# A change to a kernel

A Trainium2 kernel in raw Bass. Each change is traced through the code before it is run; then its result is given, and at the end why.

## The inputs

From the reference program:

~~~python
D_MODEL = 1024
BATCH = 1
SEQ = 128
DEPTH = 2
DEC_BATCH = 1
DEC_SEQ = 128
PAST_LEN = 128
GRID_W = 64
N_EVEN = (DEPTH + 1) // 2
N_ODD = DEPTH // 2
N_DIR = 2
HY_W = D_MODEL // 2
HY_ORDER = 2
HY_BANDS = 16
HY_EMB = 1 + 2 * HY_BANDS
HY_FF = 64
ML_W = D_MODEL // 2
ML_HEADS = 4
ML_HD = ML_W // ML_HEADS
ML_CHUNK = 64
EVEN_IN = 3 * HY_W + 4 * ML_W + N_DIR * 2 * ML_HEADS
ATT_HEADS = 16
ATT_HD = D_MODEL // ATT_HEADS
ATT_KV = 4
ATT_G = ATT_HEADS // ATT_KV
WINDOW = 128
QBLOCK = 128
ROPE_BASE = 10000.0
ODD_IN = (ATT_HEADS + 2 * ATT_KV) * ATT_HD
D_FF = 2816
N_EXPERTS = 8
TOP_K = 2
EPS = 1e-6
NEG = -1e30
kernel_name = "hyena_mlstm_swa_moe_diffusion_step"
~~~

The reference program's inputs, by name, type and shape:

~~~text
x_prompt: float32 [1, 128, 1024]
x_sample: float32 [1, 128, 1024]
state_C: float32 [1, 1, 2, 4, 128, 128]
state_n: float32 [1, 1, 2, 4, 128]
state_m: float32 [1, 1, 2, 4]
cache_k: float32 [1, 1, 4, 128, 64]
cache_v: float32 [1, 1, 4, 128, 64]
c: float32 [1, 1024]
c_ctx: float32 [1024]
norm1_g: float32 [2, 1024]
norm2_g: float32 [2, 1024]
w_ada: float32 [2, 1024, 6144]
b_ada: float32 [2, 6144]
ev_w_in: float32 [1, 1024, 3600]
ev_conv: float32 [1, 3, 1536]
hy_w1: float32 [1, 33, 64]
hy_b1: float32 [1, 64]
hy_w2: float32 [1, 64, 64]
hy_b2: float32 [1, 64]
hy_w3: float32 [1, 64, 2048]
hy_freq: float32 [1, 2, 64]
hy_d: float32 [1, 2, 512]
ml_b_gate: float32 [1, 2, 2, 4]
ml_norm_g: float32 [1, 4, 128]
ev_w_out: float32 [1, 1024, 1024]
ff_w1: float32 [1, 1024, 2816]
ff_w3: float32 [1, 1024, 2816]
ff_w2: float32 [1, 2816, 1024]
at_w_qkv: float32 [1, 1024, 1536]
at_q_g: float32 [1, 64]
at_k_g: float32 [1, 64]
at_sink: float32 [1, 16]
at_w_out: float32 [1, 1024, 1024]
moe_w_router: float32 [1, 1024, 8]
moe_b_router: float32 [1, 8]
moe_w1: float32 [1, 8, 1024, 2816]
moe_w3: float32 [1, 8, 1024, 2816]
moe_w2: float32 [1, 8, 2816, 1024]
~~~

## The kernel

This version passes the check below. Parts that the changes do not touch are left out, as marked.

~~~python
from contextlib import ExitStack
import concourse.bass as bass
import numpy as np
from concourse import mybir
# ... lines 5 to 10 stand in the diff
D = 1024
KD = D // P
G = 2
T = 128
HW = 512
# ... lines 16 to 18 left out
FF = 2816
NE = 8
QH, KV, AHD = 16, 4, 64
# ... lines 22 to 29 stand in the diff
RND = float(1.5 * 2 ** 23)
CONST_COLS = {}
def _columns():
    at = 0
# ... lines 34 to 41 left out
def constants():
    c = np.zeros((P, NCONST), np.float64)
    def put(name, a):
        at, n = CONST_COLS[name]
# ... lines 46 to 91 left out
def trunk(nc, a, o):
    with ExitStack() as ctx:
        ctx.enter_context(nc.allow_non_contiguous_dma(reason="vectors of at most 4 KB into columns"))
        def sb(name, shape, dt=F32):
            return ctx.enter_context(nc.sbuf_tensor(name, shape, dt))
# ... lines 97 to 109 stand in the diff
        modc = sb("modc", [P, 2, 6, KD, G])
        ngc = sb("ngc", [P, 4, KD])
        sca = sb("sca", [P, 4, KD, G])
# ... lines 113 to 122 left out
        hyw1 = sb("hyw1", [33, 64])
        nst = sb("nst", [P, 16])
# ... lines 125 to 130 stand in the diff
        ident = C("ident")
        def ar(at, n):
            return arena[:, at:at + n]
# ... lines 134 to 162 left out
        cv = ar(9728, 256)
        Pb = [ar(9984, 1536), ar(11520, 1536)]
# ... lines 165 to 177 stand in the diff
        slot = [sem(f"slot{i}_filled") for i in range(RING)]
        tile_used = sem("tile_used")
# ... lines 180 to 214 left out
        hT_a = sem("hT_by_act")
        hT_d = sem("hT_by_dve")
# ... lines 217 to 246 left out
        gbm = sem("gate_broadcast_made")
        gbt = sem("gate_broadcast_taken")
# ... lines 249 to 269 left out
        r_ok = sem("router_tables")
        hr_mm = sem("token_rows_turned")
# ... lines 272 to 284 stand in the diff
        w_in = a["ev_w_in"][0]
        def kmaj(w, c0, n=TW):
            return w[:, c0:c0 + n].rearrange("(k p) n -> p k n", p=P)
        base_q, base_v, base_o, base_g = 3 * HW, 3 * HW + 2 * HW, 3 * HW + 3 * HW, 3 * HW + 4 * HW
        stream = [kmaj(a["w_ada"][0], TW * i) for i in range(24)]
        stream += [kmaj(w_in, base_g, 16)]
        stream += [kmaj(w_in, base_q + TW * i) for i in range(4)]
        stream += [kmaj(w_in, base_v + TW * i) for i in range(2)]
        stream += [kmaj(w_in, base_o + TW * i) for i in range(2)]
# ... lines 294 to 326 stand in the diff
        def _(sp):
            for n, src in enumerate(stream):
# ... lines 329 to 351 stand in the diff
        @block.gpsimd
        def _(pool):
# ... lines 354 to 395 left out
        def _(eng):
            sc = nc.scalar
            n_chain = [0]
            def link(ins):
                n_chain[0] += 1
                ins.then_inc(act, 1)
                eng.wait_ge(act, n_chain[0])
# ... lines 403 to 409 left out
            def stage_row(i):
# ... lines 411 to 413 left out
                sc.copy(stage[:, i % 2, :], bank[ada_bank(i)][0:2, 0:TW]).then_inc(ada_stg, 1)
            def norm_root(i):
# ... lines 416 to 422 left out
                sc.activation(rt[:, 2 * i:2 * i + 2], ssq[:, 2 * i:2 * i + 2], ACT.Sqrt, bias=C("eps"),
                              scale=1.0 / D).then_inc(n_rt, 1)
            def take_turned(s, norm):
                for half in range(2):
                    eng.wait_ge(turned, 4 * s + half + 1)
# ... lines 428 to 430 left out
                    for j in range(4):
                        k = 4 * half + j
                        src = bank[4 + half][:, P * j:P * j + P]
# ... lines 434 to 440 left out
                    ins.then_inc(hT_a, 1)
            def gate_rows_out(s):
# ... lines 443 to 454 stand in the diff
                    n = 0 if i == 5 else 1
                    eng.wait_ge(f_arg, n + 1)
                    sc.activation(sinb[0:64, 4 + n, :], sinb[0:64, 3, :], ACT.Sin).then_inc(f_sin, 1)
# ... lines 458 to 462 left out
                if i >= 18:
                    q = i - 18
                    eng.wait_ge(f_spec, q + 1)
                    sc.copy(spec[:, q // 3, q % 3, :], bank[4 + q % 2][:, :]).then_inc(f_spt, 1)
# ... lines 467 to 469 left out
            def take_proj(j, fn):
                eng.wait_ge(tile_used, (IN0 + j if j < 15 else QKV0 + j - 15) + 1)
# ... lines 472 to 523 left out
            for d in range(NDIR):
                eng.wait_ge(cs_ok, d + 1)
                sc.copy(cout[:, d, :], bank[4 + d][:, :]).then_inc(cs_t, 1)
            sc.copy(sml[:, 240:248], bank[3][:, 288:296]).then_inc(cs_t, 1)
            eng.wait_ge(hs_q, 1)
            sc.activation(sml[:, 40:48], sml[:, 32:40], ACT.Sqrt, bias=C("eps"), scale=1.0 / HD).then_inc(hs_r, 1)
# ... lines 530 to 533 left out
            for i in range(36, 48):
                stage_row(i)
# ... lines 536 to 546 stand in the diff
            for i in range(6):
                take_proj(15 + i, cols_of(qkv, TW * i))
# ... lines 549 to 563 left out
            for v in range(KV):
# ... lines 565 to 568 left out
                for i in range(12):
                    part, h = i // 4, i % 4
                    at = 8 * v + 4 * (part > 0) + h
# ... lines 572 to 581 left out
            sc.activation(rw[:, 16:32], rw[:, 16:32], ACT.Exp).then_inc(r_e, 1)
            for q in range(4):
# ... lines 584 to 620 stand in the diff
        @block.vector
        def _(eng):
            v_ = nc.vector
            n_chain = [0]
            def link(ins):
                n_chain[0] += 1
                ins.then_inc(dve, 1)
                eng.wait_ge(dve, n_chain[0])
# ... lines 629 to 696 left out
            def gate_source(s):
                l, part = s // 2, 2 + 3 * (s % 2)
                for g in range(G):
                    ins = v_.tensor_copy(Gb[:, g, :].rearrange("p (k n) -> p k n", k=KD),
                                         bc(modc[:, l, part, :, g], P))
                ins.then_inc(gbs, 1)
# ... lines 703 to 823 left out
            for r in range(2):
                A, B, Dd = spec[:, r, 0, :], spec[:, r, 1, :], spec[:, r, 2, :]
                for g in range(G):
# ... lines 827 to 836 left out
                    v_.tensor_tensor(t_[:, 2, :], t_[:, 2, :], t_[:, 3, :], ALU.add).then_inc(fz_ok, 1)
                for g in range(G):
                    eng.wait_ge(iz_mm, 2 * r + g + 1)
                    dst = xn[:, g, 0:HW] if r else u[:, g, 0:HW]
# ... lines 841 to 843 left out
            for g in range(G):
                eng.sem_inc(rows_ok, 1)
            take_turned(1, None)
            eng.wait_ge(iz_mm, 4)
# ... lines 848 to 867 stand in the diff
                link(v_.tensor_tensor(tmpf[:, q % 2, :], bank[4 + q][:, :], Gb[:, g, c], ALU.mult))
                link(v_.tensor_tensor(x[:, g, c], x[:, g, c], tmpf[:, q % 2, :], ALU.add))
            eng.sem_inc(resid, 1)
# ... lines 871 to 875 left out
            wide = ar(3072, 1280)
# ... lines 877 to 882 left out
            for g in range(G):
# ... lines 884 to 891 left out
                if g:
                    half = qkv[:, 1, 0:1280].rearrange("p (h a b n) -> p h a b n", a=2, b=2, n=16)
# ... lines 894 to 972 left out
            place = rw[:, 88:108].rearrange("p (g e) -> p g e", g=G)
# ... lines 974 to 993 left out
            eng.sem_inc(r_sel, 1)
# ... lines 995 to 1008 left out
            eng.sem_inc(y_a, 1)
            eng.sem_inc(y_d, 1)
# ... lines 1011 to 1055 stand in the diff
        @block.tensor
# ... lines 1057 to 1063 stand in the diff
                n = i if i < 24 else ADA1 + i - 24
                landed(n)
# ... lines 1066 to 1072 left out
                ins.then_inc(tile_used, 1)
            def ada_cols(i):
                l, at = i // 24, i % 24
# ... lines 1076 to 1081 left out
            for i in range(24):
# ... lines 1083 to 1087 left out
                if i == 3:
                    eng.wait_ge(ld_h, 16 * 6)
                    mm(bank[3][0:64, 0:P], hyw1[:], C("zt", 33), True, True).then_inc(f_mm, 1)
# ... lines 1091 to 1114 left out
            def turn_rows(s):
                for q in range(4):
                    g, half = q // 2, q % 2
# ... lines 1118 to 1123 left out
            def wait_hT(s):
                eng.wait_ge(hT_a, 2 * (s + 1))
                eng.wait_ge(hT_d, 2 * (s + 1))
            def rows_of(dst, n, width=TW, k8=None):
                for g in range(G):
                    for k in range(KD):
                        w = tile(n)[:, k, :] if k8 is None else k8[:, k, :]
                        ins = mm(dst[:, width * g:width * g + width], hT[:, k, T * g:T * g + T], w, k == 0, k == KD - 1)
                return ins
            def proj(j, n, kind):
# ... lines 1134 to 1137 left out
                if kind == "cols":
                    for h in range(2):
                        for k in range(KD):
# ... lines 1141 to 1147 stand in the diff
            eng.wait_ge(f_spt, 6)
            turn_rows(0)
# ... lines 1150 to 1239 left out
            for r in range(2):
                for g in range(G):
# ... lines 1242 to 1244 left out
                    mm(bank[5 + 2 * g][:, :], C("fsn"), u[:, g, 0:HW], True, True).then_inc(fz_mm, 1)
                    fill(36 + 6 * r + g)
                for g in range(G):
                    eng.wait_ge(fz_ok, 2 * r + g + 1)
                    mm(bank[1 + 2 * g][:, :], C("ic"), hyT[g][:, 0, :], True, False)
                    mm(bank[1 + 2 * g][:, :], C("is"), hyT[g][:, 2, :], False, True).then_inc(iz_mm, 1)
# ... lines 1251 to 1261 left out
            def out_proj(n0, s, w0):
                wait_hT(s)
                for i in range(4):
# ... lines 1265 to 1267 left out
                        eng.wait_ge(ro_t, n - 1)
                    rows_of(bank[n % 2], w0 + i).then_inc(tile_used, 1)
# ... lines 1270 to 1318 stand in the diff
                proj(15 + i, QKV0 + i, "rows")
            for q in range(4):
# ... lines 1321 to 1329 left out
            for q in range(3):
                for v in range(KV):
                    src = (kd[:, q, v] if q < 2 else ckd[:, v]).rearrange("p d n -> p (d n)")
# ... lines 1333 to 1379 left out
            rows_of(bank[0], None, NE, msm[:, 0:64].rearrange("p (k n) -> p k n", k=KD)).then_inc(r_mm, 1)
# ... lines 1381 to 1390 left out
            mm(bank[1][:, 8:16], ones[:, :], sel[:, 0, :], False, True)
            mm(bank[1][:, 16:24], ones[:, :], sel[:, 0, :], True, False)
# ... lines 1393 to 1463 stand in the diff
        "at_k_g", "at_sink", "at_w_out", "moe_w_router", "moe_b_router", "moe_w1", "moe_w3", "moe_w2"]
_OUTS = [("y_prompt", (1, T, D)), ("y_sample", (1, T, D)), ("C", (1, 1, NDIR, NH, HD, HD)), ("n", (1, 1, NDIR, NH, HD)),
         ("m", (1, 1, NDIR, NH)), ("k", (1, 1, KV, T, AHD)), ("v", (1, 1, KV, T, AHD))]
def kernel(**inputs):
# ... lines 1468 to 1470 left out
    arrays, ins, outs = {}, {}, {}
# ... lines 1472 to 1474 left out
        ins[name] = nc.dram_tensor(f"in_{name}", arr.shape, mybir.dt.from_np(arr.dtype), kind="ExternalInput").ap()
    for name, shape in _OUTS:
        outs[name] = nc.dram_tensor(f"out_{name}", shape, F32, kind="ExternalOutput").ap()
# ... lines 1478 to 1480 left out
~~~

## The check

Each version is built for the chip and then run in the instruction-level simulator with its race detector on. The run must end, and the outputs must be finite and agree with the reference within bounds. A version can fail by a data race, a semaphore race, a deadlock, NaN or inf, wrong values, a read of memory that it has not written, or a refusal by the build. The simulator fills memory that was never written with NaN and refuses most reads of bytes that still belong to an earlier tile.

## Change 1, to the kernel above

~~~diff
--- before.py
+++ after.py
@@ -5,6 +5,7 @@
 ALU = mybir.AluOpType
 ACT = mybir.ActivationFunctionType
 F32 = mybir.dt.float32
+F32R = mybir.dt.float32r
 I32 = mybir.dt.int32
 AX = mybir.AxisListType.X
 P = 128
@@ -22,8 +23,12 @@
 ROWS = 40
 TW = 256
 RING = 11
-NFT = FF // P
+RAW = 4
+SPL = 3
 NCH = FF // TW
+NFW = 3 * NCH
+HALFK = KD // 2
+XB = 4
 EPS = 1e-6
 NEG = -1e30
 TWO_PI = 2.0 * np.pi
@@ -97,13 +102,12 @@
         def sem(name):
             return ctx.enter_context(nc.semaphore(name))
         bank = [ctx.enter_context(nc.psum_tensor(f"bank{i}", [P, 512], F32)) for i in range(8)]
-        ring = sb("ring", [P, RING, 2048])
+        raw = sb("raw", [P, RAW, 2048])
         cst = sb("cst", [P, NCONST])
         x = sb("x", [P, G, D])
         hT = sb("hT", [P, KD, G * T])
         xn = sb("xn", [P, G, D])
         Gb = sb("Gb", [P, G, D])
-        arena = sb("arena", [P, 16896])
         stage = sb("stage", [2, 2, TW])
         condT = sb("condT", [P, KD, G])
         modb = sb("modb", [P, 2, 48])
@@ -125,6 +129,19 @@
         msm = sb("msm", [P, 96])
         mlx = sb("mlx", [ROWS, 2])
         flag = sb("flag", [1, 1], I32)
+        SPARE = (RING - RAW - 2 * SPL) * 2048
+        with nc.sbuf_tensor("raw_more", [P, RING - RAW, 2048], F32) as raw_more, \
+                nc.sbuf_tensor("arena", [P, 16896], F32) as arena:
+            pass
+        w_hi = sb("w_hi", [P, SPL, 2048], F32R)
+        w_lo = sb("w_lo", [P, SPL, 2048], F32R)
+        sb("spare", [P, SPARE])
+        x_hi = sb("x_hi", [P, KD, G * T], F32R)
+        x_lo = sb("x_lo", [P, KD, G * T], F32R)
+        sb("arena_low", [P, 12800 - 4096])
+        g_hi = sb("g_hi", [P, 2, TW], F32R)
+        g_lo = sb("g_lo", [P, 2, TW], F32R)
+        sb("arena_high", [P, 16896 - 12800 - 4 * TW])
         def C(name, rows=P):
             at, n = CONST_COLS[name]
             return cst[0:rows, at:at + n]
@@ -165,13 +182,12 @@
         PTb = [ar(13056, 1536), ar(14592, 1536)]
         qkg = ar(16128, 128)
         sinkb = ar(16256, 16)
-        xg = [ar(2048 * i, 2048).rearrange("p (k n) -> p k n", k=KD) for i in range(2)]
-        Psel = [ar(4096 + 512 * i, 512).rearrange("p (g n) -> p g n", g=G) for i in range(2)]
-        PselT = [ar(5120 + 512 * i, 512).rearrange("p (s n) -> p s n", s=2) for i in range(2)]
-        ys = ar(6144, 2048).rearrange("p (s n) -> p s n", s=2)
+        Psel = [ar(4096 + 256 * i, 256).rearrange("p (g n) -> p g n", g=G) for i in range(2)]
+        PselT = [ar(5120 + 256 * i, 256) for i in range(2)]
+        ys = ar(6144, 1024)
         acc = ar(8192, 2048).rearrange("p (g n) -> p g n", g=G)
         sa = [ar(10240 + 256 * i, 256) for i in range(2)]
-        gT = [ar(10752 + 256 * i, 256) for i in range(2)]
+        grow = [ar(10752 + 256 * i, 256) for i in range(2)]
         tmpf = ar(11264, 1024).rearrange("p (i n) -> p i n", i=2)
         rw = ar(12288, 512)
         tmpr = ar(14848, 1024).rearrange("p (i n) -> p i n", i=2)
@@ -272,13 +288,19 @@
         hr_t = sem("token_rows_taken")
         p_ok = sem("selector_built")
         gj = sem("gather_ready")
-        gj_t = sem("gather_taken")
+        gj_t = sem("selector_turned_taken")
+        x_h = sem("input_high_parts")
+        x_l = sem("input_low_parts")
         cb = sem("combine_ready")
         cb_t = sem("combine_taken")
-        h_mm = sem("even_hidden_ready")
+        hi_ok = sem("weight_high_parts")
+        lo_ok = sem("weight_low_parts")
+        split_used = sem("split_tile_used")
         h_sa = sem("hidden_silu")
         h_g = sem("hidden_gated")
-        h_w2 = sem("even_hidden_used")
+        h_t = sem("hidden_turned")
+        gh_ok = sem("hidden_high_parts")
+        gl_ok = sem("hidden_low_parts")
         y_a = sem("ffn_taken_by_act")
         y_d = sem("ffn_taken_by_dve")
         fin = sem("output_rows")
@@ -294,33 +316,55 @@
         stream += [kmaj(w_in, TW * i) for i in range(6)]
         stream += [kmaj(a["w_ada"][1], TW * i) for i in range(24)]
         stream += [kmaj(a["ev_w_out"][0], TW * i) for i in range(4)]
-        for c in range(NCH):
-            stream += [kmaj(a["ff_w1"][0], TW * c), kmaj(a["ff_w3"][0], TW * c),
-                       a["ff_w2"][0][TW * c:TW * c + TW, :].rearrange("(j p) n -> p j n", p=P)]
-        stream += [kmaj(a["at_w_qkv"][0], TW * i) for i in range(6)]
-        stream += [kmaj(a["at_w_out"][0], TW * i) for i in range(4)]
-        NPRE = len(stream)
-        assert NPRE % RING == 0 and (3 * NCH) % RING == 0
-        IN0, ADA1, WOUT, FF0 = 24, 39, 63, 67
-        QKV0, AOUT = FF0 + 3 * NCH, FF0 + 3 * NCH + 6
+        NA = len(stream)
+        late = [kmaj(a["at_w_qkv"][0], TW * i) for i in range(6)]
+        late += [kmaj(a["at_w_out"][0], TW * i) for i in range(4)]
+        IN0, ADA1, WOUT = 24, 39, 63
+        QKV0, AOUT = NA, NA + 6
+        GATHERS = NE + 1
+        MOE0 = NFW + len(late)
+        assert XB * NFW % RAW == 0 and XB * NFW % SPL == 0 and NFW % SPL == 0 and NE % XB == 0
+        def place_of(n):
+            if n < NA:
+                s, more = n % RING, 16 * (n // RING + 1)
+            else:
+                s, more = late_at(n - NA + NFW)
+            return (raw[:, s, :] if s < RAW else raw_more[:, s - RAW, :]), slot[s], more
+        def late_at(j):
+            s = j % RAW
+            return s, 16 * len(range(s, NA, RING)) + 32 * (j // RAW + 1)
         def tile(n, k=KD):
-            return ring[:, n % RING, :].rearrange("p (k n) -> p k n", k=k)
+            return place_of(n)[0].rearrange("p (k n) -> p k n", k=k)
         def ada_bank(i):
             return i % 2 if i < 24 else 0
-        FFN0 = (0, FF0, 0, FF0 % RING)
-        def expert_counts(p, par):
-            return (p * (2 * NCH) + NCH * (1 + par), p * (6 * NCH) + (NPRE + 3 * NCH * par),
-                    p * (2 * NFT) + NFT * (1 + par), 0)
-        def wait_hidden(eng, f, t):
-            if t % 2 == 0:
-                eng.wait_ge(h_mm, f[0] + (t // 2 + 1))
-            else:
-                eng.wait_ge(tile_used, f[1] + (3 * (t // 2) + 2))
-        def wait_down(eng, f, t):
-            if t % 2 == 0:
-                eng.wait_ge(h_w2, f[0] + (t // 2 + 1))
-            else:
-                eng.wait_ge(tile_used, f[1] + (3 * (t // 2) + 3))
+        FFN0 = (G, None, 0, 0, 0)
+        def expert(p, i, r):
+            e = r * NE + i
+            return (1, p, G * NCH + NCH * e, NFW * (1 + e), MOE0 + NFW * e)
+        def plus(p, step, n):
+            return n if p is None else p * step + n
+        def n_unit(f, c, g=0):
+            return plus(f[1], XB * NCH, f[2] + f[0] * c + g + 1)
+        def n_split(f, i):
+            return plus(f[1], XB * NFW, f[3] + i + 1)
+        def at_a(c):
+            return 3 * c - (c > 0)
+        def at_b(c):
+            return 3 * c + (c == 0)
+        def at_w(c):
+            return min(3 * c + 4, NFW - 1)
+        def order():
+            for c in range(NCH):
+                yield "A", c
+                yield "B", c
+                if c:
+                    yield "W", c - 1
+            yield "W", NCH - 1
+        for n_, (kind_, c_) in enumerate(order()):
+            assert n_ == {"A": at_a, "B": at_b, "W": at_w}[kind_](c_)
+        def unit_at(f, c, g):
+            b = g if f[0] == G else c % 2
+            return b, bank[b], bank[2 + g] if f[0] == G else bank[6 + b]
         STATE_STORES = 16 * (NDIR + 2)
         block = ctx.enter_context(nc.Block())
         @block.sync
@@ -329,23 +373,57 @@
                 if n >= RING:
                     sp.wait_ge(tile_used, n - RING + 1)
                 k, w = src.shape[1], src.shape[2]
-                sp.dma_start(ring[:, n % RING, 0:k * w].rearrange("p (k n) -> p k n", k=k), src
-                             ).then_inc(slot[n % RING], 16)
-            w1 = a["moe_w1"][0].rearrange("e (k p) n -> e p k n", p=P)
-            w3 = a["moe_w3"][0].rearrange("e (k p) n -> e p k n", p=P)
-            w2 = a["moe_w2"][0].rearrange("e (j p) n -> e p j n", p=P)
-            with sp.Fori(0, NE) as e:
-                for c in range(NCH):
-                    for i, w in enumerate((w1, w3, w2)):
-                        n = 3 * c + i
-                        sp.wait_ge(tile_used, e * (3 * NCH) + (NPRE + n - RING + 1))
-                        if i < 2:
-                            src = w[bass.ds(e, 1), :, :, TW * c:TW * c + TW]
-                            dst = tile(n)
-                        else:
-                            src = w[bass.ds(e, 1), :, 2 * c:2 * c + 2, :]
-                            dst = tile(n, 2)
-                        sp.dma_start(dst, src.rearrange("a p k n -> p (a k) n")).then_inc(slot[n % RING], 16)
+                dst, filled, _ = place_of(n)
+                sp.dma_start(dst[:, 0:k * w].rearrange("p (k n) -> p k n", k=k), src).then_inc(filled, 16)
+            def load(j, kind, c, w1, w3, w2):
+                s = j % RAW
+                cols_, rows_ = slice(TW * c, TW * c + TW), slice(HALFK * (kind == "B"), HALFK * (kind == "B") + HALFK)
+                if kind == "W":
+                    for i in range(2):
+                        sp.dma_start(raw[:, s, D * i:D * i + D], w2(2 * c + i)).then_inc(slot[s], 16)
+                else:
+                    t = raw[:, s, :].rearrange("p (k n) -> p k n", k=HALFK)
+                    sp.dma_start(t[:, :, 0:TW], w1(rows_, cols_)).then_inc(slot[s], 16)
+                    sp.dma_start(t[:, :, TW:2 * TW], w3(rows_, cols_)).then_inc(slot[s], 16)
+            w1 = a["ff_w1"][0].rearrange("(k p) n -> p k n", p=P)
+            w3 = a["ff_w3"][0].rearrange("(k p) n -> p k n", p=P)
+            w2 = a["ff_w2"][0].rearrange("(j p) n -> p j n", p=P)
+            for j, (kind, c) in enumerate(order()):
+                if j < RAW:
+                    sp.wait_ge(tile_used, range(j, NA, RING)[-1] + 1)
+                else:
+                    sp.wait_ge(lo_ok, j - RAW + 1)
+                load(j, kind, c, lambda r, n: w1[:, r, n], lambda r, n: w3[:, r, n], lambda i: w2[:, i, :])
+            for i, src in enumerate(late):
+                j = NFW + i
+                if i < RAW:
+                    sp.wait_ge(lo_ok, j - RAW + 1)
+                else:
+                    sp.wait_ge(tile_used, QKV0 + i - RAW + 1)
+                for h in range(2):
+                    t = raw[:, j % RAW, D * h:D * h + D].rearrange("p (k n) -> p k n", k=HALFK)
+                    sp.dma_start(t, src[:, HALFK * h:HALFK * h + HALFK, :]).then_inc(slot[j % RAW], 16)
+            e1 = a["moe_w1"][0].rearrange("e (k p) n -> e p k n", p=P)
+            e3 = a["moe_w3"][0].rearrange("e (k p) n -> e p k n", p=P)
+            e2 = a["moe_w2"][0].rearrange("e (j p) n -> e p j n", p=P)
+            def experts(r):
+                with sp.Fori(0, NE // XB) as p:
+                    for i in range(XB):
+                        f = expert(p, i, r)
+                        e = bass.ds(p * XB + i, 1)
+                        for n, (kind, c) in enumerate(order()):
+                            if r == 0 and i == 0 and n < RAW:
+                                sp.wait_ge(tile_used, QKV0 + len(late) - RAW + n + 1)
+                            sp.wait_ge(lo_ok, n_split(f, n - RAW))
+                            load(f[4] + n, kind, c,
+                                 lambda rr, nn: e1[e, :, rr, nn].rearrange("a p k n -> p (a k) n"),
+                                 lambda rr, nn: e3[e, :, rr, nn].rearrange("a p k n -> p (a k) n"),
+                                 lambda jj: e2[e, :, jj, :].rearrange("a p n -> p (a n)"))
+            experts(0)
+            sp.wait_ge(r_ok, 1)
+            crowded = sp.value_load(flag[0:1, 0:1], min_val=0, max_val=1)
+            with sp.If(crowded > 0):
+                experts(1)
             sp.wait_ge(stored_st, STATE_STORES)
             sp.wait_ge(stored_kv, 32)
             sp.wait_ge(stored, 32)
@@ -443,12 +521,34 @@
                 for q in range(4):
                     eng.wait_ge(gbm, 4 * s + q + 1)
                     sc.copy(Gb[:, q // 2, 512 * (q % 2):512 * (q % 2) + 512], bank[4 + q][:, :]).then_inc(gbt, 1)
-            def ffn_silu(f, t, NS):
-                S = NS * P
-                wait_hidden(eng, f, t)
-                if f is not FFN0 or t >= 2:
-                    eng.wait_ge(h_g, f[2] + (t - 1))
-                sc.activation(sa[t % 2][:, 0:S], bank[t % 2][:, 0:S], ACT.Silu).then_inc(h_sa, 1)
+            def high(f, i):
+                s, count = late_at(f[4] + i)
+                eng.wait_ge(slot[s], plus(f[1], XB * NFW // RAW * 32, count))
+                if f is FFN0 and i < SPL:
+                    eng.wait_ge(tile_used, NA)
+                else:
+                    eng.wait_ge(split_used, n_split(f, i - SPL))
+                sc.copy(w_hi[:, (f[3] + i) % SPL, :], raw[:, s, :]).then_inc(hi_ok, 1)
+            def silu(f, c):
+                eng.wait_ge(split_used, n_split(f, at_b(c)))
+                for g in range(f[0]):
+                    b, up, _ = unit_at(f, c, g)
+                    if f is not FFN0 or c > 0:
+                        eng.wait_ge(h_g, n_unit(f, c - (1 if f is FFN0 else 2), g))
+                    sc.activation(sa[b], up[:, 0:TW], ACT.Silu).then_inc(h_sa, 1)
+            def hidden_high(f, c):
+                for g in range(f[0]):
+                    b, _, turn = unit_at(f, c, g)
+                    eng.wait_ge(h_t, n_unit(f, c, g))
+                    sc.copy(g_hi[:, b, :], turn[:, 0:TW]).then_inc(gh_ok, 1)
+            def chunk(f, c):
+                if c:
+                    hidden_high(f, c - 1)
+                high(f, at_a(c + 1) if c < NCH - 1 else at_w(c))
+                silu(f, c)
+                if c < NCH - 1:
+                    high(f, at_b(c + 1))
+                    high(f, at_w(c))
             for i in range(24):
                 stage_row(i)
                 if i in (5, 9):
@@ -536,11 +636,18 @@
             take_turned(1, None)
             gate_rows_out(0)
             norm_root(1)
+            high(FFN0, 0)
             take_turned(2, 2)
-            for t in range(NFT):
-                ffn_silu(FFN0, t, 2)
-                if t == 1:
+            high(FFN0, 1)
+            eng.wait_ge(hT_a, 6)
+            eng.wait_ge(hT_d, 6)
+            for g in range(G):
+                sc.copy(x_hi[:, :, T * g:T * g + T], hT[:, :, T * g:T * g + T]).then_inc(x_h, 1)
+            for c in range(NCH):
+                chunk(FFN0, c)
+                if c == 0:
                     gate_rows_out(1)
+            hidden_high(FFN0, NCH - 1)
             eng.wait_ge(stored_st, STATE_STORES)
             norm_root(2)
             take_turned(3, 1)
@@ -584,37 +691,36 @@
                 eng.wait_ge(hr_mm, q + 1)
                 sc.copy(xn[:, q // 2, 512 * (q % 2):512 * (q % 2) + 512], bank[4 + q][:, :]).then_inc(hr_t, 1)
             gate_rows_out(3)
-            def experts(NS):
-                S = NS * P
-                NJ = 2 * NS + 1
-                def gather(par, reg, base):
-                    kb = 512 // S
-                    for q in range(2 * NS):
-                        eng.wait_ge(gj, reg + (base + q + 1))
-                        sc.copy(xg[par][:, kb * q:kb * q + kb, 0:S],
-                                bank[2 + q % 2][:, :].rearrange("p (k n) -> p k n", k=kb)).then_inc(gj_t, 1)
-                    eng.wait_ge(gj, reg + (base + NJ))
-                    sc.copy(PselT[par][:, 0:NS, :],
-                            bank[2][:, 0:256 * NS].rearrange("p (s n) -> p s n", s=NS)).then_inc(gj_t, 1)
-                gather(0, 0, 0)
-                with eng.Fori(0, NE // 2) as p:
-                    for par in range(2):
-                        f = expert_counts(p, par)
-                        for t in range(NFT):
-                            ffn_silu(f, t, NS)
-                            if t == 12:
-                                gather(1 - par, p * (2 * NJ), NJ * (1 + par))
-                        wait_down(eng, f, NFT - 1)
-                        eng.wait_ge(cb, p * 8 + 4 * (1 + par))
-                        for s in range(NS):
-                            ins = sc.copy(ys[:, s, 0:512], bank[4 + 2 * s][:, :])
-                        ins.then_inc(y_a, 1)
+            def gather(n0, par, p=None, step=0):
+                for q in range(2):
+                    eng.wait_ge(gj, plus(p, 3 * step, 3 * n0 + q + 1))
+                    sc.copy(x_hi[:, 4 * q:4 * q + 4, T * par:T * par + T],
+                            bank[2 + q][:, :].rearrange("p (k n) -> p k n", k=4)).then_inc(x_h, 1)
+                eng.wait_ge(gj, plus(p, 3 * step, 3 * n0 + 3))
+                sc.copy(PselT[par], bank[7][:, 0:G * T]).then_inc(gj_t, 1)
+            def experts(r):
+                gather(GATHERS * r, 0)
+                with eng.Fori(0, NE // XB) as p:
+                    for i in range(XB):
+                        f = expert(p, i, r)
+                        if i == 0:
+                            high(f, 0)
+                            high(f, 1)
+                        for c in range(NCH):
+                            chunk(f, c)
+                        if i < XB - 1:
+                            high(f, NFW)
+                        gather(GATHERS * r + i + 1, 1 - i % 2, p, XB)
+                        hidden_high(f, NCH - 1)
+                        if i < XB - 1:
+                            high(f, NFW + 1)
+                        eng.wait_ge(split_used, n_split(f, NFW - 1))
+                        sc.copy(ys[:, 0:512], bank[4][:, :]).then_inc(y_a, 1)
             eng.wait_ge(r_ok, 1)
+            experts(0)
             crowded = eng.value_load(flag[0:1, 0:1], min_val=0, max_val=1)
-            with eng.If(crowded < 1):
+            with eng.If(crowded > 0):
                 experts(1)
-            with eng.Else():
-                experts(2)
             eng.wait_ge(fin, 1)
             for g, name in enumerate(("y_prompt", "y_sample")):
                 eng.dma_start(o[name][0], x[:, g, :]).then_inc(stored, 16)
@@ -848,20 +954,44 @@
             gate_source(0)
             add_projection(0, 0)
             mod_columns(1)
-            def ffn_gate(f, t, NS):
-                S = NS * P
-                eng.wait_ge(h_sa, f[2] + (t + 1))
-                if f is not FFN0 or t >= 2:
-                    wait_down(eng, f, t - 2)
-                v_.tensor_tensor(gT[t % 2][:, 0:S], sa[t % 2][:, 0:S], bank[t % 2][:, S:2 * S], ALU.mult
-                                 ).then_inc(h_g, 1)
+            def low(f, i):
+                s, _ = late_at(f[4] + i)
+                n = (f[3] + i) % SPL
+                eng.wait_ge(hi_ok, n_split(f, i))
+                v_.tensor_tensor(w_lo[:, n, :], raw[:, s, :], w_hi[:, n, :].bitcast(F32), ALU.subtract
+                                 ).then_inc(lo_ok, 1)
+            def gated(f, c):
+                for g in range(f[0]):
+                    b, up, _ = unit_at(f, c, g)
+                    eng.wait_ge(h_sa, n_unit(f, c, g))
+                    v_.tensor_tensor(grow[b], sa[b], up[:, TW:2 * TW], ALU.mult).then_inc(h_g, 1)
+            def hidden_low(f, c):
+                for g in range(f[0]):
+                    b, _, turn = unit_at(f, c, g)
+                    eng.wait_ge(gh_ok, n_unit(f, c, g))
+                    v_.tensor_tensor(g_lo[:, b, :], turn[:, 0:TW], g_hi[:, b, :].bitcast(F32), ALU.subtract
+                                     ).then_inc(gl_ok, 1)
+            def chunk(f, c):
+                if c:
+                    hidden_low(f, c - 1)
+                low(f, at_a(c + 1) if c < NCH - 1 else at_w(c))
+                gated(f, c)
+                if c < NCH - 1:
+                    low(f, at_b(c + 1))
+                    low(f, at_w(c))
             norm_rows(1)
+            low(FFN0, 0)
             take_turned(2, 2)
-            for t in range(NFT):
-                ffn_gate(FFN0, t, 2)
-                if t == 0:
-                    gate_source(1)
-            wait_down(eng, FFN0, NFT - 1)
+            for g in range(G):
+                eng.wait_ge(x_h, g + 1)
+                v_.tensor_tensor(x_lo[:, :, T * g:T * g + T], hT[:, :, T * g:T * g + T],
+                                 x_hi[:, :, T * g:T * g + T].bitcast(F32), ALU.subtract).then_inc(x_l, 1)
+            low(FFN0, 1)
+            gate_source(1)
+            for c in range(NCH):
+                chunk(FFN0, c)
+            hidden_low(FFN0, NCH - 1)
+            eng.wait_ge(split_used, NFW)
             eng.wait_ge(gbt, 8)
             for q in range(4):
                 g, c = q // 2, slice(512 * (q % 2), 512 * (q % 2) + 512)
@@ -1011,45 +1141,59 @@
             eng.sem_inc(r_ok, 1)
             eng.wait_ge(hr_t, 4)
             gate_source(3)
-            def experts(NS):
-                S = NS * P
-                def selector(par, e):
-                    for g in range(G):
-                        ins = v_.tensor_scalar(Psel[par][:, g, 0:S], C("iota")[:, 0:S],
-                                               place[:, g, bass.ds(e + 1, 1)], None, ALU.is_equal)
-                    ins.then_inc(p_ok, 1)
-                selector(0, 0)
-                with eng.Fori(0, NE // 2) as p:
-                    for par in range(2):
-                        eng.wait_ge(gj, p * (4 * NS + 2) + (2 * NS + 1) * (par + 1))
-                        selector(1 - par, p * 2 + (par + 1))
-                        f = expert_counts(p, par)
-                        for t in range(NFT):
-                            ffn_gate(f, t, NS)
-                            if t == 2:
-                                for q in range(4):
-                                    g, c = q // 2, slice(512 * (q % 2), 512 * (q % 2) + 512)
-                                    eng.wait_ge(cb, p * 8 + (4 * par + q + 1))
-                                    v_.scalar_tensor_tensor(
-                                        acc[:, g, c], bank[2 + q % 2][:, :], gates[:, g, bass.ds(p * 2 + par, 1)],
-                                        acc[:, g, c], ALU.mult, ALU.add).then_inc(cb_t, 1)
-                        wait_down(eng, f, NFT - 1)
-                        eng.wait_ge(cb, p * 8 + 4 * (1 + par))
-                        for s in range(NS):
-                            ins = v_.tensor_copy(ys[:, s, 512:1024], bank[5 + 2 * s][:, :])
-                        ins.then_inc(y_d, 1)
+            def selector(par, r, e):
+                for g in range(G):
+                    ins = v_.tensor_scalar(Psel[par][:, g, :], C("iota")[:, P * r:P * r + P],
+                                           place[:, g, bass.ds(e + 1, 1)], None, ALU.is_equal)
+                ins.then_inc(p_ok, 1)
+            def gather(n0, par, p=None, step=0):
+                for q in range(2):
+                    eng.wait_ge(x_h, plus(p, 2 * step, G + 2 * n0 + q + 1))
+                    dst = slice(4 * q, 4 * q + 4), slice(T * par, T * par + T)
+                    v_.tensor_tensor(x_lo[:, dst[0], dst[1]], bank[2 + q][:, :].rearrange("p (k n) -> p k n", k=4),
+                                     x_hi[:, dst[0], dst[1]].bitcast(F32), ALU.subtract).then_inc(x_l, 1)
+            def combined(n0, p, step, e, h):
+                for q in (2 * h, 2 * h + 1):
+                    c = slice(512 * (q % 2), 512 * (q % 2) + 512)
+                    eng.wait_ge(cb, plus(p, 4 * step, 4 * n0 + q + 1))
+                    v_.scalar_tensor_tensor(acc[:, h, c], bank[2 + q % 2][:, :], gates[:, h, bass.ds(e, 1)],
+                                            acc[:, h, c], ALU.mult, ALU.add).then_inc(cb_t, 1)
+            def experts(r):
+                if r:
+                    eng.wait_ge(gj, 3 * GATHERS * r)
+                selector(0, r, 0)
+                gather(GATHERS * r, 0)
+                with eng.Fori(0, NE // XB) as p:
+                    for i in range(XB):
+                        f = expert(p, i, r)
+                        if i == 0:
+                            low(f, 0)
+                            low(f, 1)
+                        for c in range(NCH):
+                            chunk(f, c)
+                            if c in (1, 3):
+                                combined(GATHERS * r + i, p, XB, p * XB + i, c // 2)
+                            if c == 6:
+                                eng.wait_ge(gj, p * (3 * XB) + 3 * (GATHERS * r + i + 1))
+                                selector(1 - i % 2, r, p * XB + (i + 1))
+                        if i < XB - 1:
+                            low(f, NFW)
+                        gather(GATHERS * r + i + 1, 1 - i % 2, p, XB)
+                        hidden_low(f, NCH - 1)
+                        if i < XB - 1:
+                            low(f, NFW + 1)
+                        eng.wait_ge(split_used, n_split(f, NFW - 1))
+                        v_.tensor_copy(ys[:, 512:1024], bank[5][:, :]).then_inc(y_d, 1)
+                for h in range(G):
+                    combined(GATHERS * r + NE, None, 0, NE, h)
+            experts(0)
             crowded = eng.value_load(flag[0:1, 0:1], min_val=0, max_val=1)
-            with eng.If(crowded < 1):
+            with eng.If(crowded > 0):
                 experts(1)
-            with eng.Else():
-                experts(2)
             eng.wait_ge(gbt, 16)
+            eng.wait_ge(cb_t, 4 * GATHERS)
             for q in range(4):
                 g, c = q // 2, slice(512 * (q % 2), 512 * (q % 2) + 512)
-                eng.wait_ge(cb, 4 * NE + q + 1)
-                link(v_.scalar_tensor_tensor(acc[:, g, c], bank[2 + q % 2][:, :], gates[:, g, NE:NE + 1],
-                                             acc[:, g, c], ALU.mult, ALU.add))
-                eng.sem_inc(cb_t, 1)
                 link(v_.tensor_tensor(acc[:, g, c], acc[:, g, c], Gb[:, g, c], ALU.mult))
                 link(v_.tensor_tensor(x[:, g, c], x[:, g, c], acc[:, g, c], ALU.add))
             eng.sem_inc(fin, 1)
@@ -1057,7 +1201,8 @@
         def _(eng):
             pe = nc.tensor
             def landed(n):
-                eng.wait_ge(slot[n % RING], 16 * (n // RING + 1))
+                _, filled, count = place_of(n)
+                eng.wait_ge(filled, count)
             def mm(out, lhsT, rhs, start, stop):
                 return pe.matmul(out, lhsT, rhs, start=start, stop=stop)
             def ada_main(i):
@@ -1141,7 +1286,7 @@
                             ins = mm(b[:, TW * h:TW * h + TW], tile(n)[:, k, P * h:P * h + P], hT[:, k, :],
                                      k == 0, k == KD - 1)
                 elif kind == "gates":
-                    ins = rows_of(b, n, 16, ring[:, n % RING, 0:128].rearrange("p (k n) -> p k n", k=KD))
+                    ins = rows_of(b, n, 16, place_of(n)[0][:, 0:128].rearrange("p (k n) -> p k n", k=KD))
                 else:
                     ins = rows_of(b, n)
                 ins.then_inc(tile_used, 1)
@@ -1270,49 +1415,64 @@
             wait_hT(1)
             gate_rows(0)
             out_proj(0, 1, WOUT)
-            def hidden(f, t, NS, rhs, land):
-                S = NS * P
-                c, j = t // 2, t % 2
-                if j == 0:
-                    land(3 * c)
-                    land(3 * c + 1)
-                if f is not FFN0 or t >= 2:
-                    eng.wait_ge(h_g, f[2] + (t - 1))
-                for i in range(2):
-                    w = tile(3 * c + i + f[3])
-                    for k in range(KD):
-                        ins = mm(bank[t % 2][:, S * i:S * i + S], w[:, k, P * j:P * j + P], rhs[:, k, 0:S],
-                                 k == 0, k == KD - 1)
-                    if j == 1:
-                        ins.then_inc(tile_used, 1)
-                if j == 0:
-                    ins.then_inc(h_mm, 1)
-            def down(f, t, NS, land):
-                c, j = t // 2, t % 2
-                if j == 0:
-                    land(3 * c + 2)
-                eng.wait_ge(h_g, f[2] + (t + 1))
-                w = tile(3 * c + 2 + f[3], 2)
-                for s in range(NS):
-                    for half in range(2):
-                        ins = mm(bank[4 + 2 * s + half][:, :], gT[t % 2][:, P * s:P * s + P],
-                                 w[:, j, 512 * half:512 * half + 512], t == 0, t == NFT - 1)
-                ins.then_inc(tile_used if j == 1 else h_w2, 1)
+            def wide(f, c, i):
+                n = at_b(c) if i else at_a(c)
+                w = (f[3] + n) % SPL
+                hi, lo = (t[:, w, :].rearrange("p (k n) -> p k n", k=HALFK) for t in (w_hi, w_lo))
+                eng.wait_ge(lo_ok, n_split(f, n))
+                for g in range(f[0]):
+                    b, up, _ = unit_at(f, c, g)
+                    at = g if f is FFN0 else f[2] // NCH % 2
+                    if i == 0 and (f is not FFN0 or c > 0):
+                        eng.wait_ge(h_g, n_unit(f, c - (1 if f is FFN0 else 2), g))
+                    for kk in range(HALFK):
+                        k = HALFK * i + kk
+                        xh, xl = (t[:, k, T * at:T * at + T] for t in (x_hi, x_lo))
+                        mm(up[:, :], xh, hi[:, kk, :], k == 0, False)
+                        mm(up[:, :], xh, lo[:, kk, :], False, False)
+                        ins = mm(up[:, :], xl, hi[:, kk, :], False, k == KD - 1)
+                ins.then_inc(split_used, 1)
+            def turn_hidden(f, c):
+                for g in range(f[0]):
+                    b, _, turn = unit_at(f, c, g)
+                    eng.wait_ge(h_g, n_unit(f, c, g))
+                    for j in range(2):
+                        ins = pe.transpose(turn[:, P * j:P * j + P], grow[b][:, P * j:P * j + P], ident)
+                    ins.then_inc(h_t, 1)
+            def down(f, c):
+                n = at_w(c)
+                w = (f[3] + n) % SPL
+                hi, lo = (t[:, w, :].rearrange("p (j n) -> p j n", j=2) for t in (w_hi, w_lo))
+                eng.wait_ge(lo_ok, n_split(f, n))
+                for g in range(f[0]):
+                    b, _, _ = unit_at(f, c, g)
+                    eng.wait_ge(gl_ok, n_unit(f, c, g))
+                    for j in range(2):
+                        gh, gl = (t[:, b, P * j:P * j + P] for t in (g_hi, g_lo))
+                        first, last = c == 0 and j == 0, c == NCH - 1 and j == 1
+                        outs = [(bank[4 + 2 * g + h][:, :], slice(512 * h, 512 * h + 512)) for h in range(2)]
+                        for out, cc in outs:
+                            mm(out, gh, hi[:, j, cc], first, False)
+                            mm(out, gh, lo[:, j, cc], False, False)
+                        for out, cc in outs:
+                            ins = mm(out, gl, hi[:, j, cc], False, last)
+                ins.then_inc(split_used, 1)
             turn_rows(2)
             wait_hT(2)
             eng.wait_ge(ro_t, 4)
-            def land_ff(i):
-                landed(FF0 + i)
-            for t in range(NFT):
-                hidden(FFN0, t, 2, hT, land_ff)
-                if t == 1:
+            eng.wait_ge(x_l, 2)
+            for c in range(NCH):
+                wide(FFN0, c, 0)
+                if c:
+                    turn_hidden(FFN0, c - 1)
+                wide(FFN0, c, 1)
+                if c == 0:
                     gate_rows(1)
                     eng.wait_ge(gbt, 8)
-                if t >= 2:
-                    if t == 2:
-                        down(FFN0, 0, 2, land_ff)
-                    down(FFN0, t - 1, 2, land_ff)
-            down(FFN0, NFT - 1, 2, land_ff)
+                if c:
+                    down(FFN0, c - 1)
+            turn_hidden(FFN0, NCH - 1)
+            down(FFN0, NCH - 1)
             turn_rows(3)
             wait_hT(3)
             for i in range(6):
@@ -1393,71 +1553,60 @@
             mm(bank[1][:, 16:24], ones[:, :], sel[:, 1, :], False, True).then_inc(r_pos, 1)
             eng.wait_ge(hr_t, 4)
             gate_rows(3)
-            def experts(NS):
-                S = NS * P
-                NJ = 2 * NS + 1
-                def gather(par, reg_p, base_p, reg_g, base_g, reg_c, base_c):
-                    eng.wait_ge(p_ok, reg_p + base_p)
-                    kb = 512 // S
-                    for q in range(NJ):
-                        if q >= 2:
-                            eng.wait_ge(gj_t, reg_g + (base_g + q - 1))
-                        elif base_c:
-                            eng.wait_ge(cb_t, reg_c + base_c)
-                        if q < NJ - 1:
-                            for kk in range(kb):
-                                k = kb * q + kk
-                                for g in range(G):
-                                    ins = mm(bank[2 + q % 2][:, S * kk:S * kk + S], xn[:, g, P * k:P * k + P],
-                                             Psel[par][:, g, 0:S], g == 0, g == 1)
-                        else:
-                            for s in range(NS):
-                                for g in range(G):
-                                    ins = pe.transpose(bank[2][:, 256 * s + P * g:256 * s + P * g + P],
-                                                       Psel[par][:, g, P * s:P * s + P], ident)
-                        ins.then_inc(gj, 1)
-                def combine(par, reg_g, base_g, reg_c, base_c, reg_y, base_y):
-                    eng.wait_ge(gj_t, reg_g + base_g)
-                    eng.wait_ge(y_a, reg_y + base_y)
-                    eng.wait_ge(y_d, reg_y + base_y)
-                    for q in range(4):
-                        g, half = q // 2, q % 2
-                        if q >= 2:
-                            eng.wait_ge(cb_t, reg_c + (base_c + q - 1))
-                        for s in range(NS):
-                            ins = mm(bank[2 + half][:, :], PselT[par][:, s, P * g:P * g + P],
-                                     ys[:, s, 512 * half:512 * half + 512], s == 0, s == NS - 1)
-                        ins.then_inc(cb, 1)
-                eng.wait_ge(hr_t, 4)
-                gather(0, 0, 1, 0, 0, 0, 0)
-                eng.wait_ge(gbt, 16)
-                with eng.Fori(0, NE // 2) as p:
-                    rg, rc, rp = p * (2 * NJ), p * 8, p * 2
-                    for par in range(2):
-                        f = expert_counts(p, par)
-                        def land(i):
-                            n = 3 * NCH * par + i
-                            eng.wait_ge(slot[n % RING], p * (2 * 16 * 3) + 16 * (NPRE // RING + n // RING + 1))
-                        eng.wait_ge(gj_t, rg + NJ * (1 + par))
-                        for t in range(NFT):
-                            hidden(f, t, NS, xg[par], land)
-                            if t == 2:
-                                combine(1 - par, rg, NJ * (1 + par), rc, 4 * par, rp, par + 1)
-                            if t == 1:
-                                eng.wait_ge(y_a, rp + (par + 1))
-                                eng.wait_ge(y_d, rp + (par + 1))
-                            if t >= 1:
-                                down(f, t - 1, NS, land)
-                            if t == 12:
-                                gather(1 - par, rp, 2 + par, rg, NJ * (1 + par), rc, 4 * (1 + par))
-                        down(f, NFT - 1, NS, land)
-                combine(1, 0, NJ * (NE + 1), 0, 4 * NE, 0, NE + 1)
+            def gather(n0, par, p=None, step=0):
+                eng.wait_ge(p_ok, plus(p, step, n0 + 1))
+                if n0:
+                    eng.wait_ge(cb_t, plus(p, 4 * step, 4 * n0))
+                for q in range(2):
+                    for kk in range(4):
+                        k = 4 * q + kk
+                        for g in range(G):
+                            ins = mm(bank[2 + q][:, P * kk:P * kk + P], xn[:, g, P * k:P * k + P],
+                                     Psel[par][:, g, :], g == 0, g == 1)
+                    ins.then_inc(gj, 1)
+                for g in range(G):
+                    ins = pe.transpose(bank[7][:, T * g:T * g + T], Psel[par][:, g, :], ident)
+                ins.then_inc(gj, 1)
+            def combine(n0, p, step, r, par, h):
+                if h == 0:
+                    eng.wait_ge(gj_t, plus(p, step, (n0 + 1)))
+                    eng.wait_ge(x_l, plus(p, 2 * step, G + 2 * (n0 + 1)))
+                    eng.wait_ge(y_a, plus(p, step, n0 - r + 1))
+                    eng.wait_ge(y_d, plus(p, step, n0 - r + 1))
+                else:
+                    eng.wait_ge(cb_t, plus(p, 4 * step, 4 * n0 + 2))
+                for i in range(2):
+                    mm(bank[2 + i][:, :], PselT[par][:, T * h:T * h + T], ys[:, 512 * i:512 * i + 512], True, True
+                       ).then_inc(cb, 1)
+            def experts(r):
+                gather(GATHERS * r, 0)
+                with eng.Fori(0, NE // XB) as p:
+                    for i in range(XB):
+                        f = expert(p, i, r)
+                        n0 = GATHERS * r + i
+                        eng.wait_ge(x_l, p * (2 * XB) + (G + 2 * (n0 + 1)))
+                        for c in range(NCH):
+                            wide(f, c, 0)
+                            if c:
+                                turn_hidden(f, c - 1)
+                            wide(f, c, 1)
+                            if c == 1:
+                                eng.wait_ge(y_a, p * XB + (n0 - r + 1))
+                                eng.wait_ge(y_d, p * XB + (n0 - r + 1))
+                            if c:
+                                down(f, c - 1)
+                            if c in (1, 3):
+                                combine(n0, p, XB, r, 1 - i % 2, c // 2)
+                        gather(n0 + 1, 1 - i % 2, p, XB)
+                        turn_hidden(f, NCH - 1)
+                        down(f, NCH - 1)
+                for h in range(G):
+                    combine(GATHERS * r + NE, None, 0, r, 1, h)
             eng.wait_ge(r_ok, 1)
+            experts(0)
             crowded = eng.value_load(flag[0:1, 0:1], min_val=0, max_val=1)
-            with eng.If(crowded < 1):
+            with eng.If(crowded > 0):
                 experts(1)
-            with eng.Else():
-                experts(2)
 _INS = ["x_prompt", "x_sample", "state_C", "state_n", "state_m", "cache_k", "cache_v", "c", "c_ctx",
         "norm1_g", "norm2_g", "w_ada", "b_ada", "ev_w_in", "ev_conv", "hy_w1", "hy_b1", "hy_w2", "hy_b2", "hy_w3",
         "hy_freq", "hy_d", "ml_b_gate", "ml_norm_g", "ev_w_out", "ff_w1", "ff_w3", "ff_w2", "at_w_qkv", "at_q_g",
~~~

### Trace

1. Inventory, in diff order.
 - Constants: `F32R`, `RAW = 4`, `SPL = 3`, `NFW = 33`, `HALFK = 4`, `XB = 4`.
 - SBUF: `ring` becomes `raw` (4 tiles) and `raw_more` (7 tiles). `raw_more` and `arena` are entered and left, then overlaid by `w_hi`, `w_lo`, `x_hi`, `x_lo`, `g_hi`, `g_lo`.
 - Arena views: `xg` goes; `Psel`, `PselT`, `ys`, `grow` are resized.
 - Semaphores: `x_h`, `x_l`, `hi_ok`, `lo_ok`, `split_used`, `h_t`, `gh_ok`, `gl_ok` arrive; `h_mm`, `h_w2` go.
 - Stream tables: `place_of`, `late_at`, `expert`, `order`, `unit_at`.
 - SP: half-tile loads, experts by `Fori(0, 2)`, a second round only when crowded.
 - ACT: `high`, `silu`, `hidden_high`, `gather`. DVE: `low`, `gated`, `hidden_low`, `combined`.
 - PE: `wide`, `turn_hidden`, `down`, `gather`, `combine`. Expert hidden uses banks 0/1, turns 6/7, down 4/5, gather 2, 3 and 7.

2. Do the overlays line up? `raw_more` is 7 x 2048 floats; 3 + 3 + 1 tiles of 2048 cover it. The arena is 16896; 2048 + 2048 + 8704 + 512 + 512 + 3072 = 16896. So `x_hi` is arena 0:2048, `x_lo` 2048:4096, `g_hi` 12800:13312 and `g_lo` 13312:13824. In the expert phase `Psel` starts at 4096, `acc` ends at 10240, `rw` ends at 12800 and `tmpr` starts at 14848, so none overlap. What lived in 0:4096 before FFN0 is in omitted lines; nothing is concluded about it.

3. Does `w_hi` overwrite live weights? `high(FFN0, 0..2)` waits `tile_used` at `NA` = 24+1+4+2+2+6+24+4 = 67, so every early tile has been consumed. Later writes wait `split_used` at i-2. `low` waits `hi_ok`, inheriting that order.

4. Slot counts. Slot 0 receives early tiles 0, 11, ..., 66: seven, 112. Late index 0 then waits 112 + 32 = 144, both halves. A refill over a split tile waits `lo_ok` for j-4, which follows the full-count wait in `high`, so the two never share a slot count. For the first expert, j = 43..46 waits `tile_used` at 67+10-4+n+1 = 74..77, the users of late tiles 6..9. The loop step is 132/4*32 = 1056 for `slot`, and 132 for `lo_ok`. Consistent.

5. Order of split tiles. `order()` gives A0, B0, A1, B1, W0, A2, B2, W1; `at_a(1)=2`, `at_b(1)=3`, `at_w(0)=4`. ACT and DVE do 0, 1, then chunk 0 does 2, 3, 4; chunk 9 does 29, 30, 31; chunk 10 does 32. PE consumes A1, B1, W0 in that order. At i = 3 ACT needs `split_used` 1 and at i = 4 needs 2; neither depends on a later ACT instruction. No cycle.

6. Buffer reuse inside FFN0. `wide` A1 rewrites bank 0 after `h_g`. `turn_hidden(1)` follows `down(0)`, which waits `gl_ok`, so readers of banks 2 and 3 are done. `gated(1)` rewrites `grow` after `hidden_low(0)`, ordered by `gh_ok` after `h_t`. `gate_rows(1)` fills banks 4 to 7 and is followed by `eng.wait_ge(gbt, 8)` before `down(0)`. That explicit line protects bank readers on ACT from the next PE writer.

7. Are the f32r operands legal? `w_hi`, `x_hi` and `g_hi` are written as F32R by ACT; the low parts are written as F32R by DVE, with the high part bitcast to F32. Each DVE subtraction has at most one PSUM input. Matmuls are at most 512 columns. Nothing here is refused by a printed rule.

8. Expert counts. `gather` number n0 adds 2 to `x_h` and `x_l`, 3 to `gj`, 1 to `gj_t`. First `wide` waits `x_l` 2 + 2 = 4, met by FFN0's two and gather 0's two. `combine` at n0 = 0 waits `y_a` 1, supplied by the DVE `sem_inc`. At p = 1, i = 3, `gather(8)` waits `cb_t` 16 + 16 = 32; eight experts gave 4 each. The last combine waits `y_a` 9 = 1 + 8. `place` reaches column 9 of 10. Matching.

9. Does bank 7 have conflicting users inside the loop? The gather turn follows `down(9)`, whose `gl_ok` wait closes the chunk 9 turn in bank 7. The next turn in bank 7 is chunk 1, issued at c = 2 after `combine` has waited `gj_t`. Closed in steady state.

10. First gather: who read bank 7 before it? ACT runs `gate_rows_out(3)`, whose q = 3 waits `gbm` 16 and executes `sc.copy(Gb..., bank[4 + q][:, :]).then_inc(gbt, 1)`, a read of all of bank 7. PE runs `gate_rows(3)`, `eng.wait_ge(r_ok, 1)`, `experts(0)`, then `gather(0, 0)`. There it waits `p_ok` 1, skips `cb_t` because n0 = 0, issues the bank 2 and 3 matmuls, then `pe.transpose(bank[7][:, T * g:T * g + T], ...)`. The old gather wrote only banks 2 and 3 and stood before `eng.wait_ge(gbt, 16)`; that PE wait is deleted.

11. Could another wait order it? `r_ok` is incremented by DVE before its `hr_t` wait. `p_ok` comes from DVE's `selector(0, r, 0)` after `gate_source(3)`; DVE waits `gbt` 16 only after the experts. `hr_t` 4 is from ACT copies preceding `gate_rows_out(3)`. ACT's own gather waits `gj`, which helps only later PE work: `x_l` 4 covers the writers of banks 4 and 5. The body of `gate_rows` is omitted, but step 6's explicit wait after it and the deleted one indicate it does not wait for its own copies.

12. What does this mean on the chip? The Trainium skill's PSUM page says a TensorE write and a ScalarE read on one bank and quadrant at the same time collide, with no arbitration, and asks for a semaphore guard by bank. The 32 gather matmuls ahead of the turn may separate the two in time, but elapsed time is not an order. Columns 0:256 of bank 7 are read by the copy and written by the transpose: a write after an unordered read.

13. Remaining tail. After a crowded second round, `cb_t` 36 no longer covers the last `combined` before `acc` is read. That needs the flag set, and the DVE order there is not otherwise printed; secondary.

14. Weighing. Counts, slots and steady-state reuse hold. The first fault met is the opening gather writing bank 7 with nothing after the gate copy of that bank; it needs no crowded data. The residual doubt is the omitted body of `gate_rows`. The forecast is a reported data race on PSUM bank 7.

Verdict before the run: it fails with a data race (chance of passing: 27 in 100).

### Result

The version failed with a data race.

~~~text
PsumBankConflict: PSUM bank conflict (core 0): PE WRITE(bank7) and the earlier Activation READ(bank7) both use PSUM bank 7, partitions 0-31, and nothing orders them: the earlier instruction is Activation instruction #328 and engine PE is only synchronized with Activation instructions through #324.
Prior Instruction I-3727 : ACT TensorCopy wait:S[gate_broadcast_made]>=16 out=[dt.float32@Gb_set+1536:[[2048, 128], [1, 512]]] in=[dt.float32@bank7_set:[[512, 128], [1, 512]]]  update:S[gate_broadcast_taken]++1
Current Instruction I-11805 :  PE Matmult out=[dt.float32@bank7_set:[[512, 128], [1, 128]]] in=[dt.float32@cst_set:[[2946, 128], [1, 128]], dt.float32@arena_set+4096:[[16896, 128], [1, 128]]] start_tensor_calc=True stop_tensor_calc=True is_transpose=True tile_size=(128, 128) tile_position=(0, 0) 
~~~

## Trying a fix

Step 10 found this: Activation #328 is the q = 3 copy waiting `gate_broadcast_made` 16; PE is synchronized only through #324. PE needs `gate_broadcast_taken` 16 before its opening transpose, so the wait returns after `gate_rows(3)`. Step 13's larger count, `cb_t` 72 after a crowded round, is waited for too.

~~~diff
--- before.py
+++ after.py
@@ -1191,4 +1191,5 @@
             with eng.If(crowded > 0):
                 experts(1)
+                eng.wait_ge(cb_t, 8 * GATHERS)
             eng.wait_ge(gbt, 16)
             eng.wait_ge(cb_t, 4 * GATHERS)
@@ -1554,4 +1555,5 @@
             eng.wait_ge(hr_t, 4)
             gate_rows(3)
+            eng.wait_ge(gbt, 16)
             def gather(n0, par, p=None, step=0):
                 eng.wait_ge(p_ok, plus(p, step, n0 + 1))
~~~

All sixteen gate copies now precede the first gather on PE, including the last reader of bank 7. ACT reaches those copies before any wait on the gather, so no cycle arises. The crowded branch adds 36 to `cb_t`, making 72 reachable. The main risk is a second fault later in the expert phase, such as an omitted initialization that no longer fits the moved views. Chance of passing: 80 in 100.

The patched version passed the check.

The run confirms that the `gbt` wait removes the reported conflict; the patched version was not run on a chip. It cures the fault but orders more than it must: the opening gather's matmuls into banks 2 and 3 now wait too, though only the transpose writes bank 7. A wait just before that transpose would also serve. The `cb_t` 72 hunk was not tested alone, and whether the check takes the crowded branch is not printed.

## Why change 1 failed

The rule that the pair needs an order comes from the message. The Trainium skill's PSUM page says such a TensorE write and ScalarE read, at the same time, raise an error and can return wrong data. A chip is thus at risk if they overlap; the 16 matmuls may separate them. Before the change, the opening gather kept to banks 2 and 3, and PE's wait preceded the expert loop.

The trace in hindsight. The forecast was right. Steps 10 and 11 decided it: the deleted `gbt` wait, and the check that `r_ok`, `p_ok` and `hr_t` do not replace it.

Step 12 is false in "32 gather matmuls": two `q`, four `kk` and two `g` make 16. Step 1 is false in listing `grow` among the resized views: it is `gT` renamed, with the same offsets and the same 256 columns. Neither slip touches the verdict.

Step 11 rested on the left-out body of `gate_rows`; the message settles that doubt.

Step 13's second point is one of counting: after a crowded round `cb_t` reaches 72, so a wait for 36 does not by itself cover the last `combined`. Its clause that the DVE order there is not otherwise printed is false: the diff prints the DVE code from `combined` through the loop that reads `acc`. The patched version adds the larger wait in that branch. Whether the check's inputs set the flag is not printed, so whether the larger wait was ever reached is not settled by the pass.

To carry over. When a change gives a PSUM bank a new first writer, find the bank's earlier reads and writes by other engines, and check that some wait of the writer, directly or through another engine, covers their completion. A wait that the same change drops is a good place to look first.
